# A change to a kernel

A Trainium2 kernel in raw Bass. Each change is traced through the code before it is run; then its result is given, and at the end why.

## The inputs

From the reference program:

~~~python
D_MODEL = 1024
BATCH = 1
SEQ = 256
DEPTH = 2
N_META = 16
D_FF = 2816
NORM_EPS = 1e-6
RET_HEADS = 4
RET_DK = 128
RET_DV = 128
RET_CHUNK = 128
GDN_HEADS = 4
GDN_DK = 128
GDN_DV = 128
GDN_CONV = 4
GDN_CHUNK = 64
GDN_QKV = 2 * GDN_HEADS * GDN_DK + GDN_HEADS * GDN_DV
SWA_HEADS = 8
SWA_KV_HEADS = 2
SWA_DH = 64
SWA_WINDOW = 128
SB_HEADS = 8
SB_DH = 64
ATT_BLOCK = 128
AB_WIDTHS = (RET_HEADS * RET_DK, RET_HEADS * RET_DK, RET_HEADS * RET_DV, RET_HEADS * RET_DV,
             GDN_QKV, GDN_HEADS * GDN_DV, GDN_HEADS, GDN_HEADS)
AB_IN = 2 * RET_HEADS * RET_DK + 2 * RET_HEADS * RET_DV + GDN_QKV + GDN_HEADS * GDN_DV + 2 * GDN_HEADS
AB_OUT = RET_HEADS * RET_DV + GDN_HEADS * GDN_DV
CD_WIDTHS = (SWA_HEADS * SWA_DH, SWA_KV_HEADS * SWA_DH, SWA_KV_HEADS * SWA_DH,
             SB_HEADS * SB_DH, SB_HEADS * SB_DH, SB_HEADS * SB_DH)
CD_IN = SWA_HEADS * SWA_DH + 2 * SWA_KV_HEADS * SWA_DH + 3 * SB_HEADS * SB_DH
_drawn_inputs = setup_inputs
def setup_inputs(seed: int = 0) -> dict:
    key = jax.random.key(seed)
    ks = jax.random.split(key, 16)
    f32 = jnp.float32
    n_even = (DEPTH + 1) // 2
    n_odd = DEPTH // 2
    def dense(k, shape, fan_in):
        return jax.random.normal(k, shape, f32) * fan_in ** -0.5
    x = jax.random.normal(ks[0], (BATCH, SEQ, D_MODEL), f32)
    meta_tokens = jax.random.normal(ks[1], (N_META, D_MODEL), f32)
    norm_gains = 1.0 + 0.01 * jax.random.normal(ks[2], (DEPTH, 6, D_MODEL), f32)
    ffn_w_gate = dense(ks[3], (DEPTH, 2, D_MODEL, D_FF), D_MODEL)
    ffn_w_up = dense(ks[4], (DEPTH, 2, D_MODEL, D_FF), D_MODEL)
    ffn_w_down = dense(ks[5], (DEPTH, 2, D_FF, D_MODEL), D_FF)
    ab_w_in = dense(ks[6], (n_even, D_MODEL, AB_IN), D_MODEL)
    ab_conv_w = dense(ks[7], (n_even, GDN_CONV, GDN_QKV), GDN_CONV)
    ab_a_log = jnp.log(jax.random.uniform(ks[8], (n_even, GDN_HEADS), f32, 1.0, 16.0))
    dt = jnp.exp(jax.random.uniform(ks[9], (n_even, GDN_HEADS), f32, math.log(1e-3), math.log(1e-1)))
    ab_dt_bias = dt + jnp.log(-jnp.expm1(-dt))
    ab_out_norm = 1.0 + 0.01 * jax.random.normal(ks[10], (n_even, GDN_DV), f32)
    ab_w_out = dense(ks[11], (n_even, AB_OUT, D_MODEL), AB_OUT)
    cd_w_in = dense(ks[12], (n_odd, D_MODEL, CD_IN), D_MODEL)
    cd_sinks = jax.random.normal(ks[13], (n_odd, SWA_HEADS), f32)
    cd_w_out = dense(ks[14], (n_odd, CD_OUT, D_MODEL), CD_OUT)
    return {"x": x, "meta_tokens": meta_tokens, "norm_gains": norm_gains,
            "ffn_w_gate": ffn_w_gate, "ffn_w_up": ffn_w_up, "ffn_w_down": ffn_w_down,
            "ab_w_in": ab_w_in, "ab_conv_w": ab_conv_w, "ab_a_log": ab_a_log, "ab_dt_bias": ab_dt_bias,
            "ab_out_norm": ab_out_norm, "ab_w_out": ab_w_out,
            "cd_w_in": cd_w_in, "cd_sinks": cd_sinks, "cd_w_out": cd_w_out}
def setup_inputs(seed=0):
    import zlib
    import numpy as np
    out = dict(_drawn_inputs(seed))
    spreads = {}
    factors = {'ab_out_norm': 8.0, 'cd_sinks': 8.0}
    for name, (base, spread) in spreads.items():
        noise = np.random.default_rng([zlib.crc32(name.encode()), seed]).standard_normal(out[name].shape)
        drawn = base * np.exp(spread * noise) if base else spread * noise
        out[name] = __import__('jax').numpy.asarray(drawn.astype(out[name].dtype))
    for name, factor in factors.items():
        out[name] = (out[name] * factor).astype(out[name].dtype)
    return out
~~~

## The kernel

This version passes the check below. Parts that the changes do not touch are left out, as marked.

~~~python
from contextlib import ExitStack
import concourse.bass as bass
from concourse import mybir
import numpy as np
F32 = mybir.dt.float32
F32R = mybir.dt.float32r
ALU = mybir.AluOpType
ACT = mybir.ActivationFunctionType
AX = mybir.AxisListType
P = 128
N_META = 16
SEQ = 256
T = N_META + SEQ
D = 1024
KD = D // P
# ... lines 16 to 18 left out
CB = 256
# ... lines 20 to 22 left out
NPAIR = FF // CB
NBLK = D // CB
THIRDS = ((0, 8), (8, 15), (15, 22))
NT = len(THIRDS)
NDOWN = NBLK * NT
LAST_ROWS = ((0, 4), (4, 8), (8, 12), (12, 16), (16, 19), (19, 22))
# ... lines 29 to 34 left out
CD_IN = 2304
AB_CHUNKS = AB_IN // CB
CD_CHUNKS = CD_IN // CB
SUBLAYERS = [("ffn", 0), ("ab", 0), ("ffn", 0), ("ffn", 1), ("cd", 1), ("ffn", 1)]
SIZES = {"ffn": 2 * NPAIR + NDOWN, "ab": AB_CHUNKS + NBLK, "cd": CD_CHUNKS + NBLK}
# ... lines 40 to 44 left out
TOK = [(0, P), (P, P), (2 * P, T - 2 * P)]
AB_FIRST = {"rq": 0, "rk": 512, "rv": 1024, "rg": 1536, "gq": 2048, "gk": 2560, "gv": 3072, "gz": 3584}
# ... lines 47 to 52 left out
ROUNDS = ((0, 0), (0, 1), (1, 0), (0, 2), (1, 1), (1, 2), (2, 0), (2, 1), (3, 0), (3, 1), (2, 2), (3, 2))
POWERS = [x for x in ROUNDS if x[0] < 3]
DOUBLES = [x for x in ROUNDS if x[0] > 0]
AB_SPLITS = 3
PAIR_SWAP = [lane ^ 1 for lane in range(32)]
HS, DH = 8, 64
WINDOW = 128
NEG = -1e30
# ... lines 61 to 67 stand in the diff
    i, j = np.arange(P)[:, None], np.arange(P)[None, :]
    masks = np.zeros((P, N_MASKS, P), np.float32)
    masks[:, UPPER] = i <= j
    masks[:, UPPER32] = (i <= j) & (i // TAIL == j // TAIL)
    masks[:, LOWER] = i > j
    masks[:, LOWER32] = (i > j) & (i // TAIL == j // TAIL)
    masks[:, DIAG16] = -1.0 * (i // 16 == j // 16)
    for n, size in enumerate((16, 32, 64)):
# ... lines 76 to 89 left out
    c["c_before"] = np.concatenate([(k0 + np.arange(P)[:, None] < np.arange(q0, T)[None, :])
                                    & (k0 + np.arange(P)[:, None] >= q0) for k0, q0 in SB_TILES], axis=1).astype(np.float32)
# ... lines 92 to 95 left out
        self.engine, self.sem, self.n = engine, sem, 0
    def done(self, ins):
        ins.then_inc(self.sem, 1)
        self.n += 1
        self.engine.wait_ge(self.sem, self.n)
def build(nc, a, c, out):
# ... lines 102 to 114 left out
    with ctx:
# ... lines 116 to 121 left out
        u_hi = sb("u_hi", [KD, T], F32R)
        u_lo = sb("u_lo", [KD, T], F32R)
# ... lines 124 to 126 left out
        ident = sb("ident", [P])
# ... lines 128 to 200 left out
        ktail, vnew, S = PP[:, 0, 0:8, :], PP[:, 1, 0:HG, :], PP[:, 1, HG:2 * HG, :]
# ... lines 202 to 205 left out
        sbv = sb("sbv", [HS // 2, T])
        cq = sb("cq", [HS // 2, TP])
        kdup = sb("kdup", [2, T])
        cv = sb("cv", [T])
        window = sb("window", [3, T])
        before = sb("before", [SBW])
        sinks8 = sb("sinks8", [2, HS])
        sinks2 = sb("sinks2", [2])
        cv_tok = sb("cv_tok", [3, P])
        sbv_tok = sb("sbv_tok", [3, HS * DH])
        probs = sb("probs", [2, 4 * TP])
        probsT = sb("probsT", [8, P])
        wmx = sb("wmx", [2, 4, 8])
        zs = [sb("zs_0", [4, SBW]), sb("zs_1", [4, SBW])]
        lb = [sb("lb_0", [4, SBW]), sb("lb_1", [4, SBW])]
# ... lines 221 to 223 left out
        ps = ctx.enter_context(nc.psum_tensor("ps", [P, 8, BANK], F32))
# ... lines 225 to 241 left out
        s_used = sem("chunk_used")
# ... lines 243 to 256 left out
        s_rstd = sem("rstd_ready")
# ... lines 258 to 347 left out
        s_cdpad = sem("cd_pads_zeroed")
        s_cdc = sem("cd_chunk_copied")
        s_cvT = sem("cd_v_transposed")
        s_vTc = sem("cd_v_copied")
        s_ws = sem("window_scores")
        s_wst = sem("window_scores_read")
# ... lines 354 to 357 left out
        s_wtc = sem("window_probsT_copied")
        s_wo = sem("window_out")
        s_woc = sem("window_out_copied")
        s_z = sem("stick_scores")
        s_zc = sem("stick_scores_copied")
        s_sp = sem("stick_softplus_ready")
        s_lm = sem("stick_logs_ready")
        s_cum = sem("stick_cumulated")
        s_aw = sem("stick_exponents_ready")
        s_ae = sem("stick_exps_ready")
        s_am = sem("stick_weights_ready")
        s_so = sem("stick_out")
        s_soc = sem("stick_out_copied")
        block = ctx.enter_context(nc.Block())
        UNITS = 4
# ... lines 373 to 381 stand in the diff
            return probs[:, u % 2, 0:n * keys].rearrange("p (n c) -> p n c", c=keys)
        GROUPS = ((0, 4), (4, 8), (8, 9))
        def blocks(bank, lo_, hi_):
            return ps[:, bank, 0:(hi_ - lo_) * P].rearrange("p (n c) -> p n c", c=P)
        def round_out(r, g, z):
            if g == 2:
                bank, c0 = (6 if r == 2 else 7), ((0, P, 0), (0, P, 2 * P), (0, 0, P), (0, 0, 0))[r][z]
            else:
                bank, c0 = ((4 + 2 * g, 5 + 2 * g, 0), (4, 5, 6), (4 + 2 * g, 0, 5 + 2 * g), (0, 0, 4 + g))[r][z], 0
            lo_, hi_ = GROUPS[g]
            return ps[:, bank, c0:c0 + (hi_ - lo_) * P].rearrange("p (n c) -> p n c", c=P)
# ... lines 393 to 402 left out
        def rows(n):
            for kind, b, _, _ in subs:
                if b <= n < b + SIZES[kind]:
                    if b + SIZES[kind] == n_chunks and n - b >= 2 * NPAIR:
                        k0, k1 = LAST_ROWS[(n - b - 2 * NPAIR) % len(LAST_ROWS)]
                        return 2 * (k1 - k0)
                    if kind == "ffn" and n - b >= 2 * NPAIR:
                        k0, k1 = THIRDS[(n - b - 2 * NPAIR) % NT]
                        return k1 - k0
# ... lines 412 to 425 left out
        def two(b, tok=slice(0, T)):
# ... lines 427 to 429 left out
        ffn_tokens = [tokens(k) for k, (kind, _, _, _) in enumerate(subs) if kind == "ffn"]
# ... lines 431 to 434 left out
        def _(sp):
            sp.dma_start(ident[:, :], c["c_ident"]).then_inc(s_const, 16)
# ... lines 437 to 440 left out
            def load(n, src, cols=CB):
                if n >= NR:
                    sp.wait_ge(s_used, n - NR + 1)
                dst = raw[:, n % NR, 0:rows(n) * CB].rearrange("p (k c) -> p k c", c=cols)
                sp.dma_start(dst, src).then_inc(s_raw[n % NR], 16)
            for k, (kind, b, layer, f) in enumerate(subs):
                if kind == "ffn":
# ... lines 448 to 450 left out
                    for j in range(NPAIR - 1):
                        if k == 0 and j == 0:
                            for k0, done in ((0, s_rawa), (KD // 2, s_raw[0])):
                                sp.dma_start(raw[:, 0, k0 * CB:(k0 + KD // 2) * CB].rearrange("p (k c) -> p k c", c=CB),
                                             wg[:, k0:k0 + KD // 2, 0:CB]).then_inc(done, 16)
# ... lines 456 to 481 left out
                if kind == "ab":
                    w_in = a["ab_w_in"][0].rearrange("(k p) c -> p k c", p=P)
                    w_out = a["ab_w_out"][0].rearrange("(k p) c -> p k c", p=P)
                    for n, (what, m) in enumerate(AB_ROLE):
                        c0 = AB_FIRST[what] + m * CB
                        load(b + n, w_in[:, :, c0:c0 + CB])
                        if n == 5:
                            sp.wait_ge(s_used, b + 1)
# ... lines 490 to 492 left out
                    for i in range(NBLK):
                        c0 = block_at("ab", i) * CB
                        load(b + AB_CHUNKS + i, w_out[:, :, c0:c0 + CB])
                if kind == "cd":
                    w_in = a["cd_w_in"][0].rearrange("(k p) c -> p k c", p=P)
                    w_out = a["cd_w_out"][0].rearrange("(k p) c -> p k c", p=P)
                    for n in range(CD_CHUNKS):
                        load(b + n, w_in[:, :, CD_ORDER[n] * CB:(CD_ORDER[n] + 1) * CB])
                        if n == 4:
                            sp.wait_ge(s_used, b + 1)
# ... lines 503 to 505 left out
                            sp.dma_start(sinks8[:, 1, :], a["cd_sinks"].to_broadcast([P, HS])).then_inc(s_cdtab, 16)
# ... lines 507 to 509 left out
                    for i in range(NBLK):
                        c0 = block_at("cd", i) * CB
# ... lines 512 to 519 left out
        def _(pool):
            pool.memset(ones[:, :], 1.0).then_inc(s_ones, 1)
            for k, (kind, b, _, _) in enumerate(subs):
                if kind == "ab":
                    pool.wait_ge(s_used, b + 1)
# ... lines 525 to 528 left out
                if kind == "cd":
                    pool.wait_ge(s_used, b + 1)
                    pool.wait_ge(s_hsum, k + 1)
                    pool.memset(cq[:, :, T:TP], 0.0).then_inc(s_cdpad, 1)
# ... lines 533 to 538 left out
        def _(act):
            step = Steps(act, s_act)
            def hi(n):
                if n >= n_chunks:
                    return
                act.wait_ge(s_raw[n % NR], 16 * (n // NR + 1))
                if n >= NW:
                    act.wait_ge(s_used, n - NW + 1)
                act.activation(w_hi[:, n % NW, 0:rows(n) * CB], raw[:, n % NR, 0:rows(n) * CB], ACT.Copy)\
                    .then_inc(s_hi, 1)
# ... lines 549 to 557 left out
            def y_block(k, i, n):
# ... lines 559 to 567 left out
                act.wait_ge(s_used, n + 1)
# ... lines 569 to 574 left out
            def inverse_root(slot, bank, log_scale, tok=slice(0, T)):
                step.done(act.activation(lnv[:, tok], ps[:, bank, tok], ACT.Ln, bias=EPS, scale=1.0 / D))
                act.activation(rstd[:, slot, tok], lnv[:, tok], ACT.Exp, bias=log_scale, scale=-0.5).then_inc(s_rstd, 1)
# ... lines 578 to 580 left out
            def pre_norm(k, kind, layer, b):
                def square(g):
                    act.activation(h_sq[:, g, :, :], hT[:, 2 * g:2 * g + 2, :], ACT.Square).then_inc(s_hsq, 1)
                for g in range(KD // 2):
                    if k == 0 and g == 2:
                        act.wait_ge(s_raw[0], 16)
                        act.activation(w_hi[:, 0, RAW // 2:RAW], raw[:, 0, RAW // 2:RAW], ACT.Copy).then_inc(s_hi, 1)
# ... lines 588 to 609 left out
            def ab(k, b):
# ... lines 611 to 636 left out
                def raw_copy(i):
                    n = AB_ROT[i]
                    act.wait_ge(s_used, b + n + 1)
                    act.activation(chunk_of(n), two(AB_BANK[n]), ACT.Copy).then_inc(s_rraw, 1)
# ... lines 641 to 646 left out
                def merge_copy(m):
                    for g, (lo_, hi_) in enumerate(GROUPS[:2]):
                        act.wait_ge(s_w1, 2 * m + g + 1)
                        act.activation(w1[:, lo_:hi_, :], blocks(4 + g, lo_, hi_), ACT.Copy).then_inc(s_w1c, 1)
# ... lines 651 to 653 left out
                def v_new(t):
                    lo_, hi_ = GROUPS[t]
                    act.wait_ge(s_vn, t + 1)
                    act.activation(vnew[:, 0:hi_ - lo_, :], blocks(4, lo_, hi_), ACT.Copy).then_inc(s_vnc, 1)
                def out(t):
                    lo_, hi_ = GROUPS[t]
                    act.wait_ge(s_o, t + 1)
                    act.activation(O[:, lo_:hi_, :], blocks(5, lo_, hi_), ACT.Copy).then_inc(s_oc2, 1)
# ... lines 662 to 668 left out
                def ret_copy(h0):
                    act.wait_ge(s_pv, h0 // 2 + 1)
                    act.activation(ret[:, h0:h0 + 2, :], ps[:, 2:4, 0:T], ACT.Copy).then_inc(s_ret, 1)
# ... lines 672 to 704 left out
                for lo_, hi_ in GROUPS:
                    act.activation(dmat[:, lo_:hi_, :], blocks(4 + lo_ // 4, lo_, hi_), ACT.Copy).then_inc(s_ATc, 1)
# ... lines 707 to 729 left out
                for g, (lo_, hi_) in enumerate(GROUPS[:2]):
                    act.wait_ge(s_XT, g + 1)
                    act.activation(XX[:, 0, lo_:hi_, :], blocks(4 + g, lo_, hi_), ACT.Copy).then_inc(s_XTc, 1)
# ... lines 733 to 746 left out
                hi(b + AB_CHUNKS)
                v_new(0)
                for t, (_, n) in enumerate(TOK):
                    act.wait_ge(s_rvT, t + 1)
                    act.activation(rv_tok[0:n, t, :], ps[0:n, (2, 3, 7)[t], :], ACT.Copy).then_inc(s_rvc, 1)
# ... lines 752 to 754 left out
                hi(b + AB_CHUNKS + 1)
# ... lines 756 to 763 left out
                step.done(act.activation(attn[:, :, 0:T], ps[:, 0:4, 0:T], ACT.Ln, bias=EPS, scale=1.0 / P))
# ... lines 765 to 768 left out
                act.wait_ge(s_used, b + AB_CHUNKS)
                act.activation(u_hi[:, 0:4, :], yT[:, 0:4, :], ACT.Copy).then_inc(s_mhi, 1)
# ... lines 771 to 773 left out
                hi(b + AB_CHUNKS + 2)
                for z, tok in enumerate((slice(0, 2 * P), slice(2 * P, T))):
                    act.wait_ge(s_oe, z + 2)
                    act.activation(u_hi[:, 4:8, tok], yT[:, 4:8, tok], ACT.Copy).then_inc(s_mhi, 1)
                out_projection(k, b + AB_CHUNKS)
            def cd(k, b):
                def stick_scores(x):
                    act.wait_ge(s_z, x + 1)
                    act.activation(zs[x][:, :, :], ps[:, 4:8, 0:SBW], ACT.Copy, scale=DH ** -0.5).then_inc(s_zc, 1)
                    act.wait_ge(s_zc, x + 1)
                    step.done(act.activation(lb[x][:, :, :], zs[x][:, :, :], ACT.Abs))
                    step.done(act.activation(lb[x][:, :, :], lb[x][:, :, :], ACT.Exp, scale=-1.0))
                def stick_exp(x):
                    act.wait_ge(s_aw, x + 1)
                    act.activation(zs[x][:, :, :], zs[x][:, :, :], ACT.Exp).then_inc(s_ae, 1)
                def stick_out(x):
                    act.wait_ge(s_so, x + 1)
                    act.activation(yT[:, 4 + 2 * x:6 + 2 * x, :], two(2), ACT.Copy).then_inc(s_soc, 1)
                def window_exps(u):
                    n, keys = unit_shape(u)
                    act.wait_ge(s_wm, u + 1)
                    for m in range(n):
# ... lines 796 to 821 stand in the diff
                    if u < 3:
                        for z in range(2):
                            ins = act.activation(probsT[:, 4 * z:4 * z + 4, :], blocks(4 + z, 0, 4), ACT.Copy)
                    else:
                        act.activation(probsT[:, 0:4, :], blocks(4, 0, 4), ACT.Copy)
# ... lines 827 to 834 stand in the diff
                        act.activation(yT[:, 0:4, 0:P], blocks(6, 0, 4), ACT.Copy).then_inc(s_woc, 1)
                    elif u < 3:
                        act.activation(yT[:, 2 * u - 2:2 * u, P:2 * P], blocks(6 + u % 2, 0, 2), ACT.Copy).then_inc(s_woc, 1)
# ... lines 838 to 843 stand in the diff
                act.wait_ge(s_soc, 2)
                act.activation(u_hi[:, 4:8, :], yT[:, 4:8, :], ACT.Copy).then_inc(s_mhi, 1)
                out_projection(k, b + CD_CHUNKS)
            def last_down(f, b):
                n = b + 2 * NPAIR
                for i in range(2):
                    hi(n + i + 3)
                for t in range(2):
                    for z in range(2):
                        act.wait_ge(s_hT, 2 * t + z + 1)
                        act.activation(h_tok[:, t, z * BANK:(z + 1) * BANK], ps[:, 4 + 2 * t + z, :], ACT.Copy)\
                            .then_inc(s_htok, 1)
                for z in range(2):
                    for i in range(len(LAST_ROWS)):
                        if z or i > 1:
                            hi(n + len(LAST_ROWS) * z + i + 3)
                    for t in range(2):
                        act.wait_ge(s_used, n + len(LAST_ROWS) * (z + 1)) if t else act.wait_ge(s_yt, z + 1)
# ... lines 862 to 865 left out
                        if z:
                            act.wait_ge(s_ytot, t + 1)
                            step.done(act.activation(y_root[:, t:t + 1], y_root[:, t:t + 1], ACT.Ln, bias=EPS, scale=1.0 / D))
                            act.activation(y_root[:, t:t + 1], y_root[:, t:t + 1], ACT.Exp, bias=LN_HALF, scale=-0.5)\
                                .then_inc(s_yroot, 1)
            act.preload_act_table_set(EXP_SET)
            for g in range(2):
                act.wait_ge(s_xT, 3 + g)
                act.activation(hT[:, 4 * g:4 * g + 4, N_META + P:N_META + 2 * P],
                               ps[:, X_BANK[1][g], :].rearrange("p (m t) -> p m t", m=4), ACT.Copy).then_inc(s_xc, 1)
            act.wait_ge(s_rawa, 16)
            act.activation(w_hi[:, 0, 0:RAW // 2], raw[:, 0, 0:RAW // 2], ACT.Copy).then_inc(s_hia, 1)
            act.wait_ge(s_gains, 1)
            for k, (kind, b, layer, f) in enumerate(subs):
                pre_norm(k, kind, layer, b)
                if kind == "ffn":
                    act.preload_act_table_set(SILU_SET)
                    silu(f, 0)
                    for s in range(1, NPAIR):
                        hi(b + 2 * s + 2)
                        hi(b + 2 * s + 3)
# ... lines 887 to 889 left out
                    hi(b + 2 * NPAIR + 2)
# ... lines 891 to 906 left out
        def _(dve):
# ... lines 908 to 910 left out
            def lo(n):
                if n >= n_chunks:
                    return
                dve.wait_ge(s_hi, n + 1)
                src, dst = raw[:, n % NR, 0:rows(n) * CB], w_lo[:, n % NR, 0:rows(n) * CB]
                dve.tensor_tensor(dst, src, w_hi[:, n % NW, 0:rows(n) * CB].bitcast(F32), ALU.subtract)\
                    .then_inc(s_lo, 1)
            def scale_gate(b, f, j):
                dve.wait_ge(s_used, b + 2 * j + 1)
# ... lines 920 to 923 left out
            def product(b, f, j):
                dve.wait_ge(s_used, b + 2 * j + 2)
# ... lines 926 to 956 left out
            def input_lo(k, layer, g):
                for m in (2 * g, 2 * g + 1):
                    dve.wait_ge(s_uhi, KD * k + m + 1)
                    dve.scalar_tensor_tensor(u_lo[:, m, :], hT[:, m, :], gain(layer, norm_of(k), m),
                                             u_hi[:, m, :].bitcast(F32), ALU.mult, ALU.subtract).then_inc(s_ulo, 1)
            def make_input(k, kind, layer):
                if k:
                    dve.wait_ge(s_rstd, 2 * k)
# ... lines 965 to 981 left out
            def split_lo(half):
                dve.wait_ge(s_mhi, AB_SPLITS + half + 1)
                m = slice(4 * half, 4 * half + 4)
                dve.tensor_tensor(u_lo[:, m, :], yT[:, m, :], u_hi[:, m, :].bitcast(F32), ALU.subtract).then_inc(s_mlo, 1)
# ... lines 986 to 989 left out
            def ab(k, b):
# ... lines 991 to 995 left out
                def evac(n):
                    dve.wait_ge(s_used, b + n + 1)
                    dve.tensor_tensor(chunk_of(n), two(AB_BANK[n]), rstd_two(1), ALU.mult).then_inc(s_evac, 1)
# ... lines 999 to 1055 left out
                def out_sum(t):
                    lo_, hi_ = GROUPS[t]
                    dve.wait_ge(s_osq, t + 1)
                    dve.tensor_reduce(r9[:, lo_:hi_], XX[:, 0, lo_:hi_, :], AX.X, ALU.add).then_inc(s_oss, 1)
# ... lines 1060 to 1064 left out
                def out_gated(t):
                    c0, n = TOK[t]
# ... lines 1067 to 1071 left out
                dve.wait_ge(s_rstd, 2 * k + 1)
# ... lines 1073 to 1135 left out
                for g, (lo_, hi_) in enumerate(GROUPS):
# ... lines 1137 to 1139 left out
                    dve.tensor_tensor(XX[:, 1, lo_:hi_, :], PP[:, 1, lo_:hi_, :],
                                      ident[:, :].unsqueeze(1).to_broadcast([P, n, P]), ALU.add).then_inc(s_X0, 1)
# ... lines 1142 to 1201 left out
                lo(b + AB_CHUNKS)
# ... lines 1203 to 1205 left out
                evac(15)
# ... lines 1207 to 1211 left out
                lo(b + AB_CHUNKS + 1)
# ... lines 1213 to 1223 left out
                dve.tensor_tensor(u_lo[:, 0:4, :], yT[:, 0:4, :], u_hi[:, 0:4, :].bitcast(F32), ALU.subtract).then_inc(s_mlo, 1)
# ... lines 1225 to 1229 left out
                lo(b + AB_CHUNKS + 2)
                out_gated(2)
                for z, tok in enumerate((slice(0, 2 * P), slice(2 * P, T))):
                    dve.wait_ge(s_mhi, z + 2)
                    dve.tensor_tensor(u_lo[:, 4:8, tok], yT[:, 4:8, tok], u_hi[:, 4:8, tok].bitcast(F32), ALU.subtract)\
                        .then_inc(s_mlo, 1)
                out_projection(k, b + AB_CHUNKS)
            def cd(k, b):
                def stick_log_beta(x):
                    dve.wait_ge(s_sp, x + 1)
                    step.done(dve.scalar_tensor_tensor(lb[x][:, :, :], zs[x][:, :, :], 0.0, lb[x][:, :, :],
                                                       ALU.min, ALU.subtract))
                def stick_log_rest(x):
                    dve.wait_ge(s_cdtab, 16 * 7)
                    step.done(dve.tensor_tensor(lm[x][:, :, :], lb[x][:, :, :], zs[x][:, :, :], ALU.subtract))
                    dve.tensor_tensor(lm[x][:, :, :], lm[x][:, :, :],
                                      before[:, :].unsqueeze(1).to_broadcast([P, 4, SBW]), ALU.mult).then_inc(s_lm, 1)
                def stick_exponents(x):
                    dve.wait_ge(s_cum, x + 1)
                    dve.tensor_tensor(zs[x][:, :, :], lb[x][:, :, :], ps[:, 4:8, 0:SBW], ALU.add).then_inc(s_aw, 1)
                def window_max(u):
                    n, keys = unit_shape(u)
                    t = (0, 1, 1, 2)[u]
                    sink = (sinks8[:, 0, :], sinks8[:, 1, 0:4], sinks8[:, 1, 4:8], sinks2[:, :])[u]
                    neg_max, sink_arg = wmx[:, u % 2, 0, 0:n], wmx[:, u % 2, 3, 0:n]
                    dve.wait_ge(s_ws, u + 1)
                    if u >= 2:
                        dve.wait_ge(s_wt, u - 1)
                    for m0, src in unit_scores(u):
                        w = src.shape[1]
                        ins = dve.scalar_tensor_tensor(unit_probs(u)[:, m0:m0 + w, :], src, DH ** -0.5,
                                                       window[:, t:t + 1, 0:keys].to_broadcast([P, w, keys]),
                                                       ALU.mult, ALU.add)
                    ins.then_inc(s_wst, 1)
                    dve.wait_ge(s_wst, u + 1)
                    step.done(dve.tensor_reduce(neg_max, unit_probs(u), AX.X, ALU.max))
                    step.done(dve.tensor_tensor(neg_max, neg_max, sink, ALU.max))
                    step.done(dve.tensor_tensor(sink_arg, sink, neg_max, ALU.subtract))
                    dve.tensor_scalar(neg_max, neg_max, -1.0, None, ALU.mult).then_inc(s_wm, 1)
                def window_norm(u):
                    n, keys = unit_shape(u)
                    sink_exp, total = wmx[:, u % 2, 1, 0:n], wmx[:, u % 2, 2, 0:n]
                    dve.wait_ge(s_we, u + 1)
# ... lines 1273 to 1283 stand in the diff
                    if c_ == 2:
                        for head in range(2):
                            src = slice(head * DH, (head + 1) * DH)
                            for half in range(2):
                                dve.tensor_tensor(kdup[half * DH:(half + 1) * DH, head, :], ps[src, bank, 0:T],
                                                  rstd[src, 1, :], ALU.mult)
                        ins = dve.tensor_tensor(cv[:, :], ps[:, bank + 1, 0:T], rstd[:, 1, :], ALU.mult)
                    else:
# ... lines 1292 to 1297 stand in the diff
                        stick_log_rest(0)
                        stick_log_beta(1)
                    if st == 7:
                        stick_log_rest(1)
                        stick_exponents(0)
# ... lines 1303 to 1314 stand in the diff
            def last_down(f, b):
                n = b + 2 * NPAIR
                for z in range(2):
                    cols = slice(z * BANK, (z + 1) * BANK)
                    for i in range(len(LAST_ROWS)):
                        lo(n + len(LAST_ROWS) * z + i + 3)
                    if z == 0:
# ... lines 1322 to 1349 left out
            for k, (kind, b, layer, f) in enumerate(subs):
# ... lines 1351 to 1354 left out
                if k == 1:
                    lo(b + 2)
                lo(b + 3)
                if kind == "ffn":
                    dve.wait_ge(s_rstd, 2 * k + 1)
# ... lines 1360 to 1387 left out
        def _(pe):
            def tile(n, m, bank, rhs_hi, rhs_lo, first=True, last=True, tok=slice(0, T)):
                if m == 0:
                    pe.wait_ge(s_lo, n + 1)
                o = ps[:, bank, tok]
                for kk in range(rows(n)):
                    w = slice(kk * CB + m * P, kk * CB + m * P + P)
                    wh, wl = w_hi[:, n % NW, w], w_lo[:, n % NR, w]
                    pe.matmul(o, wh, rhs_hi[:, kk, tok], start=first and kk == 0, stop=False)
                    pe.matmul(o, wh, rhs_lo[:, kk, tok], start=False, stop=False)
                    ins = pe.matmul(o, wl, rhs_hi[:, kk, tok], start=False, stop=last and kk == rows(n) - 1)
                return ins
            def tiles(n, bank, rhs_hi, rhs_lo, first=True, last=True, final=False, between=None,
# ... lines 1401 to 1407 left out
                ins.then_inc(s_used, 1)
            def first_tiles(k, n, bank, count):
# ... lines 1410 to 1412 left out
                for g in range(KD // 2 + 1):
                    for lo_pass, g_ in ((False, g), (True, g - 1)):
                        if not 0 <= g_ < KD // 2:
                            continue
                        for kk in (2 * g_, 2 * g_ + 1):
                            pe.wait_ge(s_ulo if lo_pass else s_uhi, KD * k + kk + 1)
# ... lines 1419 to 1429 left out
                ins.then_inc(s_used, count)
# ... lines 1431 to 1456 left out
            def last_down(f, b):
                for z in range(2):
                    for i, (k0, k1) in enumerate(LAST_ROWS):
# ... lines 1460 to 1473 left out
                        ins.then_inc(s_used, 1)
# ... lines 1475 to 1482 left out
            def mm(o, lhsT, rhs, start=True, stop=True):
                return pe.matmul(o, lhsT, rhs, start=start, stop=stop, skip_group_check=True)
            def ab(k, b):
# ... lines 1486 to 1493 left out
                def proj(n, m):
                    ins = tile(b + n, m, AB_BANK[n] + m, u_hi, u_lo)
                    if m:
                        ins.then_inc(s_used, 1)
# ... lines 1498 to 1589 left out
                pe.wait_ge(s_rstd, 2 * k + 1)
# ... lines 1591 to 1689 left out
                tails(6, 0, gv, lambda h: ident[:, :]).then_inc(s_vT, 1)
# ... lines 1691 to 1751 left out
                for i in range(2):
                    for m in range(2):
                        ins = half_tile(n + i, 2 * block_at("ab", i), m, 1)
                    ins.then_inc(s_used, 1)
                for i in (2, 3):
                    tiles(n + i, 2 * block_at("ab", i), u_hi, u_lo, final=i == 3)
            def cd(k, b):
# ... lines 1759 to 1761 left out
                def stick_scores(x):
                    pe.wait_ge(s_cdc, x + 3)
                    if x:
                        pe.wait_ge(s_zc, x)
                    for h in range(4 * x, 4 * x + 4):
                        for j, (k0, q0) in enumerate(SB_TILES):
                            ins = mm(ps[:, 4 + h % 4, offs[j]:offs[j] + T - q0], sbk[half(h % 2), h // 2, k0:k0 + P],
                                     sbq[half(h % 2), h // 2, q0:T])
                    ins.then_inc(s_z, 1)
                def stick_sums(x):
                    pe.wait_ge(s_lm, x + 1)
                    pe.wait_ge(s_aw, 1) if x else pe.wait_ge(s_zc, 2)
                    for h in range(4):
                        for j, (k0, q0) in enumerate(SB_TILES):
                            for i in range(j, 3):
                                q1 = SB_TILES[i][1]
                                ins = mm(ps[:, 4 + h, offs[j] + q1 - q0:offs[j] + T - q0],
                                         masks[:, LOWER, :] if i == j else ones[:, :],
                                         lm[x][:, h, offs[i]:offs[i] + T - q1], i == j, i == 2)
                    ins.then_inc(s_cum, 1)
                def stick_out(x):
                    pe.wait_ge(s_am, x + 1)
                    if x:
                        pe.wait_ge(s_soc, x)
                    for h in range(4 * x, 4 * x + 4):
                        for j, (k0, q0) in enumerate(SB_TILES):
                            ins = mm(ps[half(h % 2), 2 + h // 2 % 2, q0:T], sbv_tok[:, j, h * DH:(h + 1) * DH],
                                     zs[x][:, h % 4, offs[j]:offs[j] + T - q0], j == 0, j == 2)
                    ins.then_inc(s_so, 1)
                def window_scores(u):
                    if u:
                        pe.wait_ge(s_wst, u)
                    for h in range(HS):
                        s_, t_ = h % 2, h // 2
                        q, kk = cq[half(s_), t_, :], kdup[half(s_), h // 4, :]
# ... lines 1797 to 1808 stand in the diff
                    if n in (3, 4):
# ... lines 1810 to 1833 stand in the diff
                            ins = pe.transpose(ps[:, 4 + m // 4, m % 4 * P:(m % 4 + 1) * P], src, ident[:, :])
                        else:
                            for kt in range((keys + P - 1) // P):
                                w = min(P, keys - kt * P)
                                o = ps[0:w, 4 + kt, m * P:(m + 1) * P] if u < 3 else \
# ... lines 1839 to 1847 stand in the diff
                    for h in range(HS):
                        s_, t_, g_ = h % 2, h // 2, slice(h // 4 * DH, h // 4 * DH + DH)
                        o = ps[half(s_), 6 + u % 2, :]
                        if u == 0:
                            ins = mm(o[:, t_ * P:(t_ + 1) * P], cv_tok[:, 0, g_], probsT[:, 4 * s_ + t_, :])
                        elif u == h // 4 + 1:
                            for kt in range(2):
                                ins = mm(o[:, t_ % 2 * P:(t_ % 2 + 1) * P], cv_tok[:, kt, g_],
                                         probsT[:, 4 * kt + h % 4, :], kt == 0, kt == 1)
                        elif u == 3:
                            for kt, (_, w) in enumerate(TOK):
# ... lines 1859 to 1864 stand in the diff
                for half_ in range(2):
                    pe.wait_ge(s_mlo, AB_SPLITS + half_ + 1)
                    for i in range(2):
                        pe.wait_ge(s_lo, n + i + 1)
                        for m in range(2):
                            ins = half_tile(n + i, 2 * block_at("cd", i), m, half_, out_tokens(k))
                        if half_:
                            ins.then_inc(s_used, 1)
                for i in (2, 3):
                    tiles(n + i, 2 * block_at("cd", i), u_hi, u_lo, final=i == 3, tok=out_tokens(k))
            def wake(count):
                for _ in range(count):
                    pe.matmul(ps[:, 5, 0:P], ones[:, :], ones[:, :], start=True, stop=True)
            def first_chunk():
                for g in range(2):
                    pe.wait_ge(s_lo, 1) if g else pe.wait_ge(s_hia, 1)
                    for part, (u_, w_) in enumerate(((u_hi, w_hi), (u_hi, w_lo), (u_lo, w_hi))):
                        if part == 1 and g == 0:
                            pe.wait_ge(s_loa, 1)
                        for kk in range(4 * g, 4 * g + 4):
                            if part != 1:
                                pe.wait_ge((s_uhi, s_uhi, s_ulo)[part], kk + 1)
                            for m in range(2):
                                w = slice(kk * CB + m * P, kk * CB + m * P + P)
                                ins = pe.matmul(ps[:, 4 + m, :T], w_[:, 0, w], u_[:, kk, :], start=part == 0 and kk == 0,
                                                stop=part == 2 and kk == KD - 1, skip_group_check=True)
                ins.then_inc(s_used, 1)
# ... lines 1892 to 1895 left out
            pe.transpose(ps[:, 0, 0:12 * KD], g_tok[:, :], ident[0:12 * KD, 0:12 * KD]).then_inc(s_gT, 1)
            for t, loaded in enumerate((s_first, s_second)):
                pe.wait_ge(loaded, 16)
                for g in range(2):
                    for m in range(4):
                        src = x_tok[:, t, (4 * g + m) * P:(4 * g + m + 1) * P]
                        ins = pe.transpose(ps[:, X_BANK[t][g], m * P:(m + 1) * P], src, ident[:, :])
                    ins.then_inc(s_xT, 1)
            pe.wait_ge(s_meta, 16)
            for m in range(KD):
                c0 = (2 + m // 4) * P + m % 4 * N_META
                ins = pe.transpose(ps[:, 7, c0:c0 + N_META], x_tok[0:N_META, 2, m * P:(m + 1) * P], ident[0:N_META, 0:N_META])
            ins.then_inc(s_xT, 1)
            wake(4)
            for k, (kind, b, layer, f) in enumerate(subs):
                if kind == "ffn":
# ... lines 1912 to 1914 left out
                    else:
# ... lines 1916 to 1918 left out
                        pe.transpose(ps[:, 0, P:P + 4 * 12], cw_tok[:, :], ident[0:4 * 12, 0:4 * 12]).then_inc(s_cwT, 1)
# ... lines 1920 to 1922 left out
                    pe.wait_ge(s_rstd, 2 * k + 1)
# ... lines 1924 to 1955 left out
~~~

## The check

Each version is built for the chip and then run in the instruction-level simulator with its race detector on. The run must end, and the outputs must be finite and agree with the reference within bounds. A version can fail by a data race, a semaphore race, a deadlock, NaN or inf, wrong values, a read of memory that it has not written, or a refusal by the build. The simulator fills memory that was never written with NaN and refuses most reads of bytes that still belong to an earlier tile.

## Change 1, to the kernel above

~~~diff
--- before.py
+++ after.py
@@ -61,7 +61,8 @@
 SB_TILES = [(0, 0), (P, P), (T - P, 2 * P)]
 SBW = sum(T - q0 for _, q0 in SB_TILES)
 CD_ORDER = [3, 5, 4, 6, 2, 0, 1, 7, 8]
-CD_BANK = (0, 2, 4, 0, 2, 0, 2, 0, 2)
+CD_BANK = (0, 2, 4, 0, 2, 0, 2, 2, 2)
+CD_EARLY = 7
 def shape_constants():
     c = {}
     c["c_ident"] = np.eye(P, dtype=np.float32)
@@ -373,9 +374,9 @@
         def unit_shape(u):
             return ((8, P), (4, 2 * P), (4, 2 * P), (2, T))[u]
         def unit_scores(u):
-            if u == 0:
-                return [(4 * z, ps[:, z, :].rearrange("p (n c) -> p n c", c=P)) for z in range(2)]
             n, keys = unit_shape(u)
+            if u < 3:
+                return [(n // 2 * z, ps[:, z, :].rearrange("p (n c) -> p n c", c=keys)) for z in range(2)]
             return [(0, ps[:, 0:n, 0:keys])]
         def unit_probs(u):
             n, keys = unit_shape(u)
@@ -796,26 +797,7 @@
                         act.activation(unit_probs(u)[:, m, :], unit_probs(u)[:, m, :], ACT.Exp,
                                        bias=wmx[:, u % 2, 0, m:m + 1], accum_out=wmx[:, u % 2, 2, m:m + 1])
                     act.activation(wmx[:, u % 2, 1, 0:n], wmx[:, u % 2, 3, 0:n], ACT.Exp).then_inc(s_we, 1)
-                for st in range(1, CD_CHUNKS + 1):
-                    if st > 1:
-                        hi(b + st + 2)
-                    if st in (5, 6):
-                        act.activation(lb[st - 5][:, :, :], lb[st - 5][:, :, :], ACT.Ln, bias=1.0).then_inc(s_sp, 1)
-                    if st in (4, 5):
-                        stick_scores(st - 4)
-                    if st == 8:
-                        stick_exp(0)
-                window_exps(0)
-                act.wait_ge(s_cvT, 1)
-                act.activation(cv_tok[:, 0:2, :], ps[:, 4, 0:2 * P].rearrange("p (t c) -> p t c", c=P), ACT.Copy)
-                act.activation(cv_tok[0:16, 2, :], ps[0:16, 4, 2 * P:3 * P], ACT.Copy)
-                for t in range(3):
-                    act.activation(sbv_tok[:, t, :], ps[:, 5 + t, :], ACT.Copy).then_inc(s_vTc, 1)
-                for u in range(UNITS):
-                    if u + 1 < UNITS:
-                        window_exps(u + 1)
-                    if u == 0:
-                        stick_exp(1)
+                def window_transposed(u):
                     act.wait_ge(s_wt, u + 1)
                     if u:
                         act.wait_ge(s_wo, u)
@@ -827,8 +809,7 @@
                         ins = act.activation(probsT[0:16, 4:6, :], ps[0:16, 5, 0:2 * P].rearrange("p (n c) -> p n c", c=P),
                                              ACT.Copy)
                     ins.then_inc(s_wtc, 1)
-                    if u == 2:
-                        stick_out(0)
+                def window_out(u):
                     act.wait_ge(s_wo, u + 1)
                     src = ps[:, 6 + u % 2, :]
                     if u == 0:
@@ -838,6 +819,36 @@
                     else:
                         act.activation(yT[:, 0:4, 2 * P:T], src[:, 0:64].rearrange("p (n c) -> p n c", c=16), ACT.Copy)\
                             .then_inc(s_woc, 1)
+                for st in range(1, CD_EARLY + 1):
+                    if st > 1:
+                        hi(b + st + 2)
+                    if st in (5, 6):
+                        act.activation(lb[st - 5][:, :, :], lb[st - 5][:, :, :], ACT.Ln, bias=1.0).then_inc(s_sp, 1)
+                    if st in (4, 5):
+                        stick_scores(st - 4)
+                stick_exp(0)
+                hi(b + 10)
+                window_exps(0)
+                window_exps(1)
+                act.wait_ge(s_cvT, 1)
+                act.activation(cv_tok[:, 0:2, :], ps[:, 4, 0:2 * P].rearrange("p (t c) -> p t c", c=P), ACT.Copy)
+                act.activation(cv_tok[0:16, 2, :], ps[0:16, 4, 2 * P:3 * P], ACT.Copy).then_inc(s_vTc, 1)
+                window_transposed(0)
+                stick_exp(1)
+                window_out(0)
+                hi(b + 11)
+                window_exps(2)
+                window_transposed(1)
+                window_out(1)
+                window_exps(3)
+                for t in range(3):
+                    act.wait_ge(s_cvT, t + 2)
+                    act.activation(sbv_tok[:, t, :], ps[:, (2, 3, 0)[t], :], ACT.Copy).then_inc(s_vTc, 1)
+                window_transposed(2)
+                window_out(2)
+                stick_out(0)
+                window_transposed(3)
+                window_out(3)
                 act.wait_ge(s_woc, UNITS)
                 act.activation(u_hi[:, 0:4, :], yT[:, 0:4, :], ACT.Copy).then_inc(s_mhi, 1)
                 stick_out(1)
@@ -1273,11 +1284,7 @@
                     step.done(dve.tensor_tensor(total, total, sink_exp, ALU.add))
                     step.done(dve.reciprocal(total, total))
                     dve.tensor_tensor(unit_probs(u), unit_probs(u), over(total, [P, n, keys]), ALU.mult).then_inc(s_wp, 1)
-                for st in range(1, CD_CHUNKS + 1):
-                    if 1 < st < CD_CHUNKS:
-                        lo(b + st + 2)
-                    if st == 1:
-                        dve.wait_ge(s_rstd, 2 * k + 1)
+                def evac(st):
                     c_ = CD_ORDER[st - 1]
                     dve.wait_ge(s_used, b + st)
                     bank = CD_BANK[st - 1]
@@ -1292,6 +1299,12 @@
                         to, m = (cq, c_) if c_ < 2 else ((sbq, sbk, sbv)[(c_ - 3) // 2], (c_ - 3) % 2)
                         ins = dve.tensor_tensor(to[:, 2 * m:2 * m + 2, 0:T], two(bank), rstd_two(1), ALU.mult)
                     ins.then_inc(s_cdc, 1)
+                for st in range(1, CD_EARLY + 1):
+                    if st > 1:
+                        lo(b + st + 2)
+                    else:
+                        dve.wait_ge(s_rstd, 2 * k + 1)
+                    evac(st)
                     if st == 5:
                         stick_log_beta(0)
                     if st == 6:
@@ -1303,12 +1316,18 @@
                 step.done(dve.tensor_copy(sinks8[:, 0, :].rearrange("p (s a) -> p s a", s=2),
                                           sinks8[:, 1, :].rearrange("p (a s) -> p s a", s=2)))
                 window_max(0)
+                lo(b + 10)
+                window_max(1)
                 stick_exponents(1)
-                lo(b + CD_CHUNKS + 2)
-                for u in range(UNITS):
-                    if u + 1 < UNITS:
-                        window_max(u + 1)
-                    window_norm(u)
+                window_norm(0)
+                evac(8)
+                window_max(2)
+                window_norm(1)
+                lo(b + 11)
+                evac(9)
+                window_max(3)
+                window_norm(2)
+                window_norm(3)
                 split_lo(0)
                 split_lo(1)
                 out_projection(k, b + CD_CHUNKS)
@@ -1797,12 +1816,12 @@
                         if u == 0:
                             ins = mm(ps[:, s_, t_ * P:(t_ + 1) * P], q[:, 0:P], kk[:, 0:P])
                         elif u == h // 4 + 1:
-                            ins = mm(ps[:, h % 4, 0:2 * P], q[:, P:2 * P], kk[:, 0:2 * P])
+                            ins = mm(ps[:, h % 4 // 2, h % 2 * 2 * P:(h % 2 + 1) * 2 * P], q[:, P:2 * P], kk[:, 0:2 * P])
                         elif u == 3:
                             ins = mm(ps[t_ * TAIL:(t_ + 1) * TAIL, s_, 0:T], q[:, 2 * P:TP], kk[:, 0:T])
                     ins.then_inc(s_ws, 1)
                 first_tiles(k, b, CD_BANK[0], 2)
-                for n in range(2, CD_CHUNKS):
+                for n in range(2, CD_EARLY):
                     if n > 2:
                         pe.wait_ge(s_cdc, n - 2 if n < 5 else n - 1)
                     tiles(b + n, CD_BANK[n], u_hi, u_lo, between=(lambda: pre_norm_sum(k, "cd")) if n == 2 else None)
@@ -1810,24 +1829,14 @@
                         stick_scores(n - 3)
                     if n == 6:
                         stick_sums(0)
-                pe.wait_ge(s_cdc, CD_CHUNKS)
-                pe.wait_ge(s_cdpad, 1)
-                window_scores(0)
-                stick_sums(1)
-                window_scores(1)
-                pe.wait_ge(s_aw, 2)
-                for t, (c0, n) in enumerate(TOK):
-                    pe.transpose(ps[0:n, 4, t * P:(t + 1) * P], cv[:, c0:c0 + n], ident[:, :])
-                for t, (k0, _) in enumerate(SB_TILES):
-                    for m in range(4):
-                        ins = pe.transpose(ps[:, 5 + t, m * P:(m + 1) * P], sbv[:, m, k0:k0 + P], ident[:, :])
-                ins.then_inc(s_cvT, 1)
-                for u in range(UNITS):
+                def chunk_tile(n, m):
+                    ins = tile(b + n, m, CD_BANK[n] + m, u_hi, u_lo)
+                    if m:
+                        ins.then_inc(s_used, 1)
+                def window_transposes(u):
                     n, keys = unit_shape(u)
-                    if u + 2 < UNITS:
-                        window_scores(u + 2)
                     pe.wait_ge(s_wp, u + 1)
-                    pe.wait_ge(s_wtc, u) if u else pe.wait_ge(s_vTc, 3)
+                    pe.wait_ge(s_wtc, u) if u else pe.wait_ge(s_vTc, 1)
                     for m in range(n):
                         src = unit_probs(u)[:, m, :]
                         if u == 0:
@@ -1839,9 +1848,7 @@
                                     ps[0:w, 4 + kt // 2, (2 * (kt % 2) + m) * P:(2 * (kt % 2) + m + 1) * P]
                                 ins = pe.transpose(o, src[:, kt * P:kt * P + w], ident[:, :])
                     ins.then_inc(s_wt, 1)
-                    if u == 1:
-                        pe.wait_ge(s_wst, 3)
-                        stick_out(0)
+                def window_out(u):
                     pe.wait_ge(s_wtc, u + 1)
                     if u >= 2:
                         pe.wait_ge(s_woc, u - 1)
@@ -1859,6 +1866,38 @@
                                 ins = mm(o[:, t_ * 16:(t_ + 1) * 16], cv_tok[0:w, kt, g_],
                                          probsT[0:w, 2 * kt + s_, t_ * TAIL:t_ * TAIL + 16], kt == 0, kt == 2)
                     ins.then_inc(s_wo, 1)
+                pe.wait_ge(s_cdc, CD_EARLY)
+                pe.wait_ge(s_cdpad, 1)
+                window_scores(0)
+                chunk_tile(7, 0)
+                window_scores(1)
+                stick_sums(1)
+                chunk_tile(7, 1)
+                pe.wait_ge(s_aw, 2)
+                for t, (c0, n) in enumerate(TOK):
+                    ins = pe.transpose(ps[0:n, 4, t * P:(t + 1) * P], cv[:, c0:c0 + n], ident[:, :])
+                ins.then_inc(s_cvT, 1)
+                window_scores(2)
+                window_transposes(0)
+                pe.wait_ge(s_cdc, 8)
+                chunk_tile(8, 0)
+                window_out(0)
+                window_scores(3)
+                window_transposes(1)
+                chunk_tile(8, 1)
+                window_out(1)
+                pe.wait_ge(s_cdc, 9)
+                pe.wait_ge(s_wst, 4)
+                for t, (k0, _) in enumerate(SB_TILES):
+                    for m in range(4):
+                        ins = pe.transpose(ps[:, (2, 3, 0)[t], m * P:(m + 1) * P], sbv[:, m, k0:k0 + P], ident[:, :])
+                    ins.then_inc(s_cvT, 1)
+                window_transposes(2)
+                window_out(2)
+                pe.wait_ge(s_vTc, 4)
+                stick_out(0)
+                window_transposes(3)
+                window_out(3)
                 stick_out(1)
                 n = b + CD_CHUNKS
                 pe.wait_ge(s_wtc, UNITS)
~~~

### Trace

1. The hunks, in order.
 - Constants: `CD_BANK[7]` goes from 0 to 2, and `CD_EARLY = 7` is new.
 - `unit_scores`: units 0 to 2 now read PSUM banks 0 and 1, each viewed as (n, keys).
 - ACT: the tail loop becomes `window_transposed` and `window_out` plus a straight schedule. It moves `hi(b + 10)` and `hi(b + 11)`, counts `s_vTc` to 4, and copies `sbv_tok` from banks 2, 3, 0.
 - DVE: `evac(st)` becomes a function, and `evac(8)`, `evac(9)`, `lo(b + 10)`, `lo(b + 11)` are interleaved with the window units.
 - PE `window_scores`: units 1 and 2 go to bank `h % 4 // 2`, half `h % 2`.
 - PE: chunks 7 and 8 become `chunk_tile` calls among the window work. The `sbv` transposes move from banks 5 to 7 to banks 2, 3, 0, with `s_cvT` counted to 4.

2. Layout of units 1 and 2. For h=0..3 (u=1), PE writes bank 0 columns 0:256, bank 0 256:512, bank 1 0:256, bank 1 256:512. DVE takes (n, keys) = (4, 256) and gets pieces `n // 2 * z` = 0 and 2, each of two heads with c=256. So probs row m equals h % 4. `probsT[:, 4 * kt + h % 4, :]` and sinks `0:4` use that order, and u=2 takes heads 4..7 with sinks `4:8`. For u=0, `n // 2 * z` is 0 or 4, as before. Each score matmul starts and stops alone. The second start in a bank clears written-bits, not data (the Trainium skill, PSUM page), so the first head's scores stay. Layout agrees.

3. Does anything overwrite banks 0 and 1 too soon? `window_scores(u)` has `pe.wait_ge(s_wst, u)`, and `s_wst` rides the last of the two DVE reads. VectorE is strict FIFO by the skill's PSUM page, so that increment covers both pieces. Before unit 0, `pe.wait_ge(s_cdc, CD_EARLY)` shows chunk 5 (banks 0, 1) and chunk 6 (banks 2, 3) evacuated. Bank 0 is reused for the third `sbv` transpose after `pe.wait_ge(s_wst, 4)`. Closed.

4. Banks 2 and 3. Chunk 7 writes bank 2, then 3, after `s_cdc` 7. `evac(8)` waits `s_used` b+8, which sits on the m=1 tile; matmuls complete in program order, so it covers m=0. Chunk 8 follows `pe.wait_ge(s_cdc, 8)`, and the `sbv` transposes follow `s_cdc` 9. `stick_out(0)` writes these banks after `s_vTc` 4, hence after ACT read all three transposes. `stick_out(1)` keeps `s_soc` 1. The removed `pe.wait_ge(s_wst, 3)` guarded scores of units 1 and 2 in banks 2 and 3; those scores no longer go there. Closed.

5. Banks 4 to 7. `stick_sums(1)` waits `s_aw` 1, the end of DVE's first read. The `cv` transposes into bank 4 wait `s_aw` 2. `window_transposes(0)` waits `s_vTc` 1, which rides the second `cv_tok` copy; ScalarE is FIFO, so both reads of bank 4 are over. Later transposes wait `s_wtc` u. `window_out(0)` and `(1)` write banks 6 and 7 after `s_aw` 2; units 2 and 3 wait `s_woc` 1 and 2. Closed.

6. Is `s_cvT` / `s_vTc` counted right? PE increments once for `cv` and once per t, giving 1, 2, 3, 4. ACT waits 1, then `t + 2` = 2, 3, 4. ACT increments once after `cv_tok` and three times for `sbv_tok`; PE waits 1 and 4. Each semaphore has one incrementing engine, in order.

7. Weight slots: could `hi(b + 11)` starve? NW is left out, but the old code ran `hi(b + 11)` before the window work that feeds the out projection. With NW=2 that would need `s_used` b+10, an out-projection chunk, so the passing code excludes it. Take the tight case NW=3: `hi(b + 10)` needs `s_used` b+8 and `hi(b + 11)` needs b+9. The hi set is still b+4..b+9 in the loop, then b+10 and b+11; `lo` has the same set.

8. Schedule by hand, first part. ACT at st=7 does `hi(b+9)`, needing `s_used` b+7 (chunk 6), which PE finishes after `s_cdc` 5. DVE does `lo(b+9)`, `evac(7)`, then `stick_exponents(0)` on `s_cum` 1. ACT `stick_exp(0)` passes on `s_aw` 1 and stands at `hi(b+10)`. PE does `window_scores(0)`, then chunk 7 m=0 with `lo(b+7)` made at st=5. DVE `window_max(0)` needs only `s_ws` 1, so `s_wst` 1 releases `window_scores(1)`. `stick_sums(1)` has `s_lm` 2 and `s_aw` 1. Chunk 7 m=1 gives `s_used` b+8. Then `hi(b+10)`, `lo(b+10)`, `window_max(1)`, `stick_exponents(1)` run: no cycle.

9. Middle part. ACT `window_exps(0)` and `(1)` have `s_wm` 1 and 2. `window_norm(0)` gives `s_wp` 1, and `evac(8)` gives `s_cdc` 8. PE: `s_aw` 2, `cv` transposes, `window_scores(2)` on `s_wst` 2, transposes(0), `s_wt` 1, chunk 8 m=0 into bank 2. ACT `window_transposed(0)` gives `s_wtc` 1, so PE `window_out(0)` runs. DVE `window_max(2)` needs `s_ws` 3 and `s_wt` 1, both present, then `window_norm(1)` needs `s_we` 2, present. PE `window_scores(3)` has `s_wst` 3, transposes(1) has `s_wp` 2 and `s_wtc` 1, then chunk 8 m=1 gives `s_used` b+9. ACT at `hi(b+11)` is released, and none of the steps that PE took wanted anything after it. Closed.

10. Last part. DVE: `lo(b+11)`, `evac(9)`, `window_max(3)` (`s_ws` 4, `s_wt` 2), `window_norm(2)` (`s_we` 3). ACT: `window_exps(2)`, `window_transposed(1)` (`s_wt` 2, `s_wo` 1), `window_out(1)`, `window_exps(3)`. PE `window_out(1)` needs `s_wtc` 2, then `s_cdc` 9 and `s_wst` 4, then the `sbv` transposes. ACT copies those before `window_transposed(2)`. PE unit 2 uses `s_wp` 3, `s_wtc` 2 then 3, `s_woc` 1. `stick_out(0)` needs `s_am` 1, whose producer is left out but takes `stick_exp(0)`, long done. Unit 3 and `stick_out(1)` follow. It drains.

11. Small buffers. `window_max(2)` rewrites probs slot 0 after `s_wt` 1 and the wmx slot after `window_norm(0)`, which had waited `s_we` 1. Unit 3 does the same on slot 1 with `s_wt` 2. `probsT` is rewritten only after `s_wo` u. `sbv` is complete at `s_cdc` 9, and `cv` was written by `evac(5)`. Chunk 8 reads `u_hi` and `u_lo`; ACT rewrites `u_hi` only after `s_woc` 4, which follows PE past chunk 8.

12. Out projection. Its banks come from the left-out `block_at`. The new late ACT read is bank 0, before `window_transposed(3)` in ACT order, so PE's `pe.wait_ge(s_wtc, UNITS)` covers it. Banks 2 and 3 end with `stick_out(1)` as before.

13. Legality: `chunk_tile` closes each accumulation group before other matmuls enter that bank, DVE scores have one PSUM input, and 2 × 256 fp32 fits one bank. No fault was found. The riskiest new access is the `sbv` transpose into banks 2, 3, 0 while window units run; `s_cdc` 9 and `s_wst` 4 close it. The forecast is a pass, with the left-out Pool lines and `block_at` as the remaining doubt.

Verdict before the run: it passes the check (chance of passing: 88 in 100).

### Result

The version failed with a data race.

~~~text
PsumBankConflict: PSUM bank conflict (core 0): PE WRITE(ps) and the earlier PE WRITE(ps) both use PSUM bank 0, partitions 0-31, and nothing orders them: the earlier instruction is PE instruction #6542 and engine PE is only synchronized with PE instructions through #6517. PSUM collision: two Tensor Engine matmuls from different row tiles (stationary operands at SBUF partitions 0 and 64, tiling mode 64x128) write the same PSUM bank quadrant (partitions 0-127 and 0-127) without ordering. The PE array runs different row tiles of one tiling mode concurrently; on trn2 this is NRT error 1004 (PSUM_COLLISION) at 4 or more fp32 columns per matmul and silently wrong sums at 1-2 columns.
Prior Instruction I-10360 :  PE Matmult wait:S[window_scores_read]>=1 out=[dt.float32@ps_set:[[4096, 128], [1, 256]]] in=[dt.float32@kdup_119_set:[[544, 64], [1, 256]], dt.float32@cq_118_set+128:[[1152, 64], [1, 128]]] start_tensor_calc=True stop_tensor_calc=True tile_size=(64, 128) tile_position=(0, 0) 
Current Instruction I-10361 :  PE Matmult out=[dt.float32@ps_set+256:[[4096, 128], [1, 256]]] in=[dt.float32@kdup_119_set+34816:[[544, 64], [1, 256]], dt.float32@cq_118_set+73856:[[1152, 64], [1, 128]]] start_tensor_calc=True stop_tensor_calc=True tile_size=(64, 128) tile_position=(64, 0) 
~~~

## Trying a fix

The message names two PE writes of PSUM bank 0: columns 0:256 from `kdup`/`cq` at SBUF partition 0, tile position (0, 0), and columns 256:512 from partition 64, tile position (64, 0). In `window_scores(1)` these are heads 0 and 1: `half(s_)` picks the row tile by `h % 2`, while the change's bank `h % 4 // 2` puts both heads in one bank. No wait stands between them, and queue order does not separate row tiles. Heads 2 and 3 in bank 1, and unit 2, repeat the slip. Units 0 and 3 already use bank `s_`. The repair must give each row tile its own bank: bank `s_`, half `t_ % 2`. A bank then holds every second head, so DVE must write alternate probs rows to keep row `h % 4` for the sinks, transposes and `window_out`. A wait between heads would instead need an extra semaphore.

~~~diff
--- before.py
+++ after.py
@@ -376,7 +376,11 @@
         def unit_scores(u):
             n, keys = unit_shape(u)
+            if u == 0:
+                return [(unit_probs(u)[:, 4 * z:4 * z + 4, :], ps[:, z, :].rearrange("p (n c) -> p n c", c=keys))
+                        for z in range(2)]
             if u < 3:
-                return [(n // 2 * z, ps[:, z, :].rearrange("p (n c) -> p n c", c=keys)) for z in range(2)]
-            return [(0, ps[:, 0:n, 0:keys])]
+                split = unit_probs(u).rearrange("p (a s) c -> p s a c", s=2)
+                return [(split[:, z, :, :], ps[:, z, :].rearrange("p (n c) -> p n c", c=keys)) for z in range(2)]
+            return [(unit_probs(u), ps[:, 0:n, 0:keys])]
         def unit_probs(u):
             n, keys = unit_shape(u)
@@ -1267,7 +1271,7 @@
                     if u >= 2:
                         dve.wait_ge(s_wt, u - 1)
-                    for m0, src in unit_scores(u):
+                    for dst, src in unit_scores(u):
                         w = src.shape[1]
-                        ins = dve.scalar_tensor_tensor(unit_probs(u)[:, m0:m0 + w, :], src, DH ** -0.5,
+                        ins = dve.scalar_tensor_tensor(dst, src, DH ** -0.5,
                                                        window[:, t:t + 1, 0:keys].to_broadcast([P, w, keys]),
                                                        ALU.mult, ALU.add)
@@ -1817,5 +1821,5 @@
                             ins = mm(ps[:, s_, t_ * P:(t_ + 1) * P], q[:, 0:P], kk[:, 0:P])
                         elif u == h // 4 + 1:
-                            ins = mm(ps[:, h % 4 // 2, h % 2 * 2 * P:(h % 2 + 1) * 2 * P], q[:, P:2 * P], kk[:, 0:2 * P])
+                            ins = mm(ps[:, s_, t_ % 2 * 2 * P:(t_ % 2 + 1) * 2 * P], q[:, P:2 * P], kk[:, 0:2 * P])
                         elif u == 3:
                             ins = mm(ps[t_ * TAIL:(t_ + 1) * TAIL, s_, 0:T], q[:, 2 * P:TP], kk[:, 0:T])
~~~

Within each unit, bank 0 now takes only even heads and bank 1 only odd heads, and `s_wst` separates the units. Bank z, half a lands in probs row 2a + z, which is `h % 4`, so the consumers stay right. The new risk is the strided probs view passing the builder; its rearrange and integer index have printed likes. A later fault in the left-out Pool lines or `block_at` may still show, but the counts recounted in the schedule hold, so a pass is likely. Chance of passing: 86 in 100.

The patched version passed the check.

The run confirms that the patched version passes the check; it was not run on a chip. The patch cures the fault: bank `s_` separates the row tiles without an added wait. Units 1 and 2 keep two DVE reads each, now into alternate probs rows. The cause's "need an extra semaphore" is too strong: `s_ws` with more increments and new counts could order the heads. No other printed line needs mending.

## Why change 1 failed

The deciding rule is in the Trainium skill's PSUM page and in the message: matmuls from different row tiles may not write one bank quadrant at the same time, and disjoint columns do not help. Before the change each head of units 1 and 2 had its own bank, by `ps[:, h % 4, 0:2 * P]`.

The fault is real on trn2: the skill page reports error 1004 at 4 or more fp32 columns per matmul, and these matmuls have 256.

The trace in hindsight. Step 2 went wrong, and step 13 repeated it. Step 2 listed the exact writes, "bank 0 columns 0:256, bank 0 256:512", and, of the shared bank, asked only whether the second start would clear the first head's data. It took that as enough, without looking at the partitions of the operands. Step 3 then tested banks 0 and 1 only against DVE reads and earlier chunks, never one head's matmul against the next, so its "Closed" went too far.

The line `q, kk = cq[half(s_), t_, :], kdup[half(s_), h // 4, :]` shows adjacent heads on different partition halves, and the neighbouring unit 0 and unit 3 lines keep them in different banks. The PSUM page cited in step 2 holds the row-tile warning.

Step 4's "matmuls complete in program order" serves for the semaphore there, but does not order concurrent row tiles. The layout finding in step 2, row m equal to h % 4, was right, and the patched version keeps that row order.

To carry over. When a change packs matmul outputs of fewer than 128 contraction rows into a shared PSUM bank, check the start partition of each stationary operand: unsynchronised matmuls from different row tiles of one tiling mode must not write the same bank quadrant, even in disjoint columns. Separate banks are the simple way to keep them apart.
